# A change to a kernel

A Trainium2 kernel in raw Bass. Each change is traced through the code before it is run; then its result is given, and at the end why.

## The inputs

From the reference program:

~~~python
D_MODEL = 1024
BATCH = 1
SEQ = 128
DEPTH = 2
DEC_BATCH = 1
DEC_SEQ = 512
PAST_LEN = 128
GRID_W = 64
EPS = 1e-6
GLA_HEADS = 4
GLA_DK = 64
GLA_DV = 128
GLA_LOWRANK = 16
GLA_TAU = 16.0
GLA_CHUNK = 64
GLA_QK = GLA_HEADS * GLA_DK
GLA_V = GLA_HEADS * GLA_DV
POOL_GROUPS = 4
POOL_GROUP_DIM = 128
POOL_WINDOWS = (2, 4, 8, 16)
POOL_DIM = POOL_GROUPS * POOL_GROUP_DIM
IN0_DIM = 2 * GLA_QK + 2 * GLA_V + 2 * GLA_LOWRANK + POOL_DIM
MIX0_DIM = GLA_V + POOL_DIM
ATT_HEADS = 16
ATT_KV_HEADS = 4
ATT_HD = 64
ATT_WINDOW = 128
ATT_BLOCK = 128
ROPE_THETA = 10000.0
IN1_DIM = (ATT_HEADS + 2 * ATT_KV_HEADS) * ATT_HD
PEER_HEADS = 8
PEER_NKEYS = 128
PEER_N = PEER_NKEYS * PEER_NKEYS
PEER_QDIM = 256
PEER_HALF = PEER_QDIM // 2
PEER_TOPK = 16
PEER_TOK_BLOCK = 128
kernel_name = 'hybrid_flow_ctx_prefix_step'
~~~

The reference program's inputs, by name, type and shape:

~~~text
x_prompt: float32 [1, 128, 1024]
x_sample: float32 [1, 512, 1024]
state_l0_gla: float32 [1, 2, 4, 64, 128]
cache_l1_k: float32 [1, 128, 4, 64]
cache_l1_v: float32 [1, 128, 4, 64]
c: float32 [1, 1024]
c_ctx: float32 [1024]
l0_w_mod: float32 [1024, 6144]
l0_b_mod: float32 [6144]
l0_norm1: float32 [1024]
l0_w_in: float32 [1024, 2080]
l0_w_alpha_f: float32 [16, 256]
l0_b_alpha_f: float32 [256]
l0_w_alpha_b: float32 [16, 256]
l0_b_alpha_b: float32 [256]
l0_gla_norm: float32 [128]
l0_pool_w: float32 [4, 128, 128]
l0_pool_scale: float32 [512]
l0_w_out: float32 [1024, 1024]
l0_norm2: float32 [1024]
l0_peer_wq: float32 [1024, 2048]
l0_peer_keys: float32 [8, 2, 128, 128]
l0_peer_u: float32 [16384, 1024]
l0_peer_v: float32 [16384, 1024]
l1_w_mod: float32 [1024, 6144]
l1_b_mod: float32 [6144]
l1_norm1: float32 [1024]
l1_w_in: float32 [1024, 1536]
l1_q_norm: float32 [64]
l1_k_norm: float32 [64]
l1_sink: float32 [16]
l1_w_out: float32 [1024, 1024]
l1_norm2: float32 [1024]
l1_peer_wq: float32 [1024, 2048]
l1_peer_keys: float32 [8, 2, 128, 128]
l1_peer_u: float32 [16384, 1024]
l1_peer_v: float32 [16384, 1024]
~~~

## The kernel

This version passes the check below. Parts that the changes do not touch are left out, as marked.

~~~python
from contextlib import ExitStack
import numpy as np
import concourse.bass as bass
from concourse import mybir
F32 = mybir.dt.float32
I32 = mybir.dt.int32
U32 = mybir.dt.uint32
U8 = mybir.dt.uint8
ALU = mybir.AluOpType
ACT = mybir.ActivationFunctionType
AX = mybir.AxisListType
P = 128
D = 1024
DK = D // P
PROMPT_TILES = 1
LATENT_TILES = 4
# ... lines 17 to 27 left out
QH, KVH, HD = 16, 4, 64
IN1 = (QH + 2 * KVH) * HD
GRID_W = 64
PH, NKEYS, TOPK = 8, 128, 16
SLOTS = PH * TOPK
RING = 8
MODW = 6 * D
def decay_constants():
# ... lines 36 to 53 left out
    return (np.ascontiguousarray(sums.transpose(2, 0, 1, 3)) * scale,
            np.ascontiguousarray(key.transpose(1, 0, 2)) * scale,
            np.ascontiguousarray(masks.transpose(2, 0, 1, 3)))
def pool_constants():
# ... lines 58 to 73 left out
    return np.ascontiguousarray(out.transpose(2, 0, 1, 3))
def rope_constants():
    half = HD // 2
    inv = (1.0 / (np.float32(10000.0) ** (np.arange(0, half, 2, dtype=np.float32) / half))).astype(np.float32)
# ... lines 78 to 83 left out
    shape = (LATENT_TILES, P, HD)
    return np.ascontiguousarray(np.stack([np.concatenate(cos, -1).reshape(shape), np.concatenate(sin, -1).reshape(shape)])
# ... lines 86 to 124 left out
class Stage:
    def __init__(self, core, tag, units=0, rate=None):
        self.core, self.tag, self.stack, self.sems = core, tag, ExitStack(), []
        self.units = units
        self.rate, self.on_pe = rate if rate else (0.0, None)
    def __enter__(self):
        self.stack.__enter__()
        self.base = self.core.bg.goal if self.core.bg else 0
        if self.rate:
            self.core.bg.on_pe = self.on_pe
# ... lines 135 to 141 left out
    def tick(self, name, eng, unit):
        if self.core.bg and self.rate:
            self.core.bg.upto(name, eng, self.base + int(unit * self.rate))
    def sb(self, name, shape, dt=F32):
        return self.stack.enter_context(self.core.nc.sbuf_tensor(f"{self.tag}_{name}", shape, dt))
    def ps(self, name, shape):
        return self.stack.enter_context(self.core.nc.psum_tensor(f"{self.tag}_{name}", shape, F32))
# ... lines 149 to 151 left out
class Order:
    def __init__(self, eng, sem):
        self.eng, self.sem, self.n = eng, sem, 0
    def __call__(self, ins):
        ins.then_inc(self.sem, 1)
        self.n += 1
        self.eng.wait_ge(self.sem, self.n)
def broadcast_row(row):
    return row.partition_broadcast(P)
def cond_of(tiles):
    return 0 if tiles[0] < PROMPT_TILES else 1
def modulation_stage(core, layer, tag, rate=None):
# ... lines 164 to 166 left out
    with Stage(core, tag, CHUNKS, rate) as s:
# ... lines 168 to 181 left out
        def _(sp):
# ... lines 183 to 185 left out
            wv = a[f"l{layer}_w_mod"].rearrange("(k p) n -> p k n", p=P)
            bias = a[f"l{layer}_b_mod"]
            for n in range(CHUNKS + 2):
                if n >= 2:
                    sp.wait_ge(add_done, n - 1)
                    sp.dma_start(core.env["mods"][:, layer * MODW + (n - 2) * CH:layer * MODW + (n - 1) * CH],
# ... lines 192 to 208 left out
        def _(dve):
# ... lines 210 to 213 left out
            nc.vector.tensor_tensor(act_c[:], cond[:], gate[:], ALU.mult).then_inc(silu_done, 1)
            for n in range(CHUNKS):
                dve.wait_ge(mm_done, n + 1)
                dve.wait_ge(b_in[n % 2], n // 2 * 16 + 16)
                nc.vector.tensor_tensor(m[:, n % 2, :], m[:, n % 2, :], ps[0:2, n % 2, :], ALU.add).then_inc(add_done, 1)
# ... lines 219 to 242 left out
def norm_stage(core, tag, tiles, layer, norm, which, hT, rate=None):
# ... lines 244 to 247 left out
    base = layer * MODW + which * 3 * D
    with Stage(core, tag, NT, rate) as s:
        gain = s.sb("gain", [P, D])
        ma = s.sb("scale", [P, D])
        mb = s.sb("shift", [P, D])
        junk = s.sb("junk", [P, D])
        ss = s.sb("ss", [P, NT])
        ps = s.ps("ps", [P, 2, D])
# ... lines 256 to 260 left out
        def _(sp):
            sp.dma_start(gain[:], broadcast_row(norm)).then_inc(mod_in, 16)
            sp.dma_start(ma[:], broadcast_row(env["mods"][c, base + D:base + 2 * D])).then_inc(mod_in, 16)
            sp.dma_start(mb[:], broadcast_row(env["mods"][c, base:base + D])).then_inc(mod_in, 16)
# ... lines 265 to 280 left out
        def _(dve):
            order = Order(dve, dve_order)
            dve.wait_ge(mod_in, 48)
            order(nc.vector.scalar_tensor_tensor(ma[:], ma[:], 1.0, gain[:], ALU.add, ALU.mult))
            dve.wait_ge(sq_done, 1)
            nc.vector.tensor_scalar(ss[:], ss[:], 1.0 / D, EPS, ALU.mult, ALU.add).then_inc(mean_done, 1)
            dve.wait_ge(sqrt_done, 1)
            order(nc.vector.reciprocal(ss[:], ss[:]))
            for i, t in enumerate(tiles):
                order(nc.vector.scalar_tensor_tensor(h[:, t, :], x[:, t, :], ss[:, i:i + 1], ma[:], ALU.mult, ALU.mult))
                nc.vector.tensor_tensor(h[:, t, :], h[:, t, :], mb[:], ALU.add).then_inc(h_done, 1)
# ... lines 292 to 302 left out
def projection_stage(core, tag, NT, hT, w_dram, n_out, chunk, out, rate=None):
# ... lines 304 to 346 left out
def output_stage(core, tag, tiles, layer, rows, w_dram, rate=None):
# ... lines 348 to 351 left out
    base = layer * MODW + 2 * D
    with Stage(core, tag, 2 * NT, rate) as s:
        w = s.sb("w", [P, DK, D])
        g = s.sb("gate", [P, D])
        rT = s.sb("rT", [P, min(2, NT), DK, P])
        tmp = s.sb("tmp", [P, D])
        pt = s.ps("pt", [P, D])
        po = s.ps("po", [P, 2, D])
# ... lines 360 to 363 left out
        def _(sp):
            sp.dma_start(w[:], w_dram.rearrange("(k p) n -> p k n", p=P)).then_inc(w_in, 16)
            sp.dma_start(g[:], broadcast_row(env["mods"][c, base:base + D])).then_inc(g_in, 16)
# ... lines 367 to 400 left out
        def _(dve):
            dve.wait_ge(g_in, 16)
            for t in range(NT):
# ... lines 404 to 407 left out
                nc.vector.tensor_tensor(tmp[:], po[:, t % 2, :], g[:], ALU.mult).then_inc(gated, 1)
                dve.wait_ge(gated, t + 1)
                xt = x[:, tiles[t], :]
                nc.vector.tensor_tensor(xt, xt, tmp[:], ALU.add).then_inc(added, 1)
                s.tick("vector", dve, 2 * t + 2)
def decay_stage(core, tag, tiles, pr, la, st, wsum_key, rate=None):
# ... lines 414 to 416 left out
    with Stage(core, tag, NT, rate) as s:
# ... lines 418 to 518 left out
        def _(dve):
# ... lines 520 to 527 left out
            for t in range(NT):
# ... lines 529 to 532 left out
                nc.vector.tensor_tensor(ku[:], kx[:], k_rows, ALU.mult).then_inc(ku_done, 1)
# ... lines 534 to 543 left out
            for i in range(LATENT_TILES - 1):
                for d, (src, dst) in enumerate(((i, i + 1), (LATENT_TILES - 1 - i, LATENT_TILES - 2 - i))):
                    for hh in range(2):
                        j = 2 * d + hh
                        order(nc.vector.scalar_tensor_tensor(st[:, d, dst, hh, :], st[:, d, src, hh, :],
                                                             eb[:, src, j:j + 1],
                                                             cs[:, src, j, :], ALU.mult, ALU.add))
def gla_stage(core, tag, tiles, pr, la, st, mix, rate=None):
# ... lines 552 to 554 left out
    HALVES = 2
# ... lines 556 to 560 left out
    with Stage(core, tag, UN * BATCHES, rate) as s:
# ... lines 562 to 591 left out
        def _(pe):
            pe.wait_ge(const_in, 48)
            for n in range(UN):
                t, half = divmod(n, HALVES)
                if n:
                    pe.wait_ge(e_done, 2 * n)
                if half == 0:
# ... lines 599 to 602 left out
                for d in range(2):
                    if d:
                        pe.wait_ge(e_done, 2 * n + 1)
                    for c in range(2):
                        mm = nc.tensor.matmul(pd[:, c * 512:(c + 1) * 512], la[:, t, d * QK + half * P:d * QK + (half + 1) * P],
# ... lines 608 to 610 left out
                for jb in range(BATCHES):
# ... lines 612 to 622 left out
                    for j in range(jb * BATCH, min(SC, (jb + 1) * BATCH)):
                        for hh in range(2):
                            lo = 64 * hh
                            if j == 0:
                                keys, queries = qkT[lo:lo + 64, 2 + half, :], qkT[lo:lo + 64, half, :]
# ... lines 628 to 634 left out
                if half == 0 and t:
                    pe.wait_ge(mix_done, t)
                for hh in range(2):
                    head, lo = 2 * half + hh, 64 * hh
                    mm = nc.tensor.matmul(po[:, hh, half * DV:(half + 1) * DV], sc[:, hh, :], pr[:, t, V0 + head * DV:V0 + (head + 1) * DV],
                                          start=True, stop=not latent)
                    if latent:
                        for d in range(2):
                            mm = nc.tensor.matmul(po[:, hh, half * DV:(half + 1) * DV], qe[lo:lo + 64, d, LEVELS, :],
                                                  st[lo:lo + 64, d, t, half, :], start=False, stop=(d == 1))
                mm.then_inc(o_mm, 1)
        @block.scalar
        def _(act):
            for n in range(UN):
                t, half = divmod(n, HALVES)
                if half == 0:
# ... lines 651 to 662 left out
                if half == 1:
# ... lines 664 to 671 left out
        def _(dve):
# ... lines 673 to 675 left out
            for n in range(UN):
                t, half = divmod(n, HALVES)
# ... lines 678 to 680 left out
                qq = qkT[:, half, :].unsqueeze(1).to_broadcast([P, SL, P])
                kk = qkT[:, 2 + half, :].unsqueeze(1).to_broadcast([P, SL, P])
                for d in range(2):
                    dve.wait_ge(e_done, 2 * n + d + 1)
                    nc.vector.tensor_tensor(qe[:, d], e[:, d], qq, ALU.mult).then_inc(qe_done, 1)
                    dve.wait_ge(qe_done, 2 * n + d + 1)
                    nc.vector.tensor_tensor(ke[:, d], e[:, d], kk, ALU.mult).then_inc(ke_done, 1)
                for j in range(SC):
# ... lines 689 to 692 left out
                    if j == 0:
                        x = nc.vector.tensor_scalar(sc[:], src, 2.0, None, ALU.mult)
# ... lines 695 to 703 left out
                if half == 1:
                    dve.wait_ge(sq_done, t + 1)
                    order(nc.vector.tensor_reduce(ss[:], sq[:].rearrange("p (h v) -> p h v", h=HEADS0), AX.X, ALU.add))
                    nc.vector.tensor_scalar(ss[:], ss[:], 1.0 / DV, EPS, ALU.mult, ALU.add).then_inc(mean_done, 1)
# ... lines 708 to 710 left out
                    order(nc.vector.tensor_tensor(sg[:], sg[:], pr[:, t, R0:R0 + VW], ALU.mult))
                    sg3 = sg[:].rearrange("p (h v) -> p h v", h=HEADS0)
                    order(nc.vector.tensor_tensor(sg3, sg3, gn[:].unsqueeze(1).to_broadcast([P, HEADS0, DV]), ALU.mult))
# ... lines 714 to 716 left out
                    order(nc.vector.tensor_tensor(sq[:].rearrange("p (hf b v) -> p hf b v", hf=2, b=2), po_heads, rstd, ALU.mult))
                    nc.vector.tensor_tensor(mix[:, tiles[t], 0:VW], sq[:], sg[:], ALU.mult).then_inc(mix_done, 1)
def pool_stage(core, tag, tiles, pr, mix, rate=None):
# ... lines 720 to 722 left out
    with Stage(core, tag, NT, rate) as s:
# ... lines 724 to 728 left out
        py = s.ps("py", [P, 2, VW])
# ... lines 730 to 769 left out
        def _(dve):
            dve.wait_ge(const_in, 48)
            for t in range(NT):
                dve.wait_ge(y_mm, t + 1)
                nc.vector.tensor_tensor(mix[:, tiles[t], VW:], py[:, t % 2, :], psc[:], ALU.mult).then_inc(y_done, 1)
                s.tick("vector", dve, t + 1)
def qk_stage(core, tag, tiles, which, pr, qT, kT, vc, rate=None):
# ... lines 777 to 783 left out
    with Stage(core, tag, 2 * NT, rate) as s:
# ... lines 785 to 830 left out
        def _(dve):
            order = Order(dve, dve_order)
            dve.wait_ge(const_in, 32 if prompt else 80 if cache else 48)
            for t, lt in enumerate(which):
# ... lines 835 to 838 left out
                order(nc.vector.tensor_reduce(ss[:], sq3, AX.X, ALU.add))
                nc.vector.tensor_scalar(ss[:], ss[:], 1.0 / HD, EPS, ALU.mult, ALU.add).then_inc(mean_done, 1)
                dve.wait_ge(sqrt_done, t + 1)
                order(nc.vector.reciprocal(ss[:], ss[:]))
                order(nc.vector.tensor_tensor(qk, qk, ss[:].unsqueeze(2).to_broadcast([P, QKH, HD]), ALU.mult))
                order(nc.vector.tensor_tensor(qk[:, 0:QH], qk[:, 0:QH], gain[:, 0:1, :].to_broadcast([P, QH, HD]), ALU.mult))
                order(nc.vector.tensor_tensor(qk[:, QH:], qk[:, QH:], gain[:, 1:2, :].to_broadcast([P, KVH, HD]), ALU.mult))
                if not prompt:
                    for x2 in range(2):
# ... lines 848 to 850 left out
                        order(nc.vector.tensor_tensor(part(t23, x2), part(qk, 1 - x2),
                                                      sin.to_broadcast([P, QKH, 2, HD // 4]), ALU.mult))
                    order(nc.vector.tensor_tensor(qk, qk, rope[:, 0, lt:lt + 1, :].to_broadcast([P, QKH, HD]), ALU.mult))
                    order(nc.vector.tensor_tensor(qk, qk, t23, ALU.add))
# ... lines 855 to 885 left out
def attention_stage(core, tag, tiles, which, pr, qT, kT, vc, rows, rate=None):
# ... lines 887 to 900 left out
    with Stage(core, tag, UN, rate) as s:
# ... lines 902 to 980 left out
        def _(dve):
            order = Order(dve, dve_order)
            dve.wait_ge(const_in, 32)
            for n in range(UN + 2):
                if n < UN:
# ... lines 986 to 992 left out
                    nc.vector.tensor_tensor_reduce(sc[:, n % 2, 0:w], pscore[:, n % 2, 0:w],
                                                   win[:, m0:m0 + len(keys), :].rearrange("p t n -> p (t n)"), 1.0,
                                                   sink[:, head:head + 1], ALU.add, ALU.max,
                                                   mx[:, n % 2:n % 2 + 1]).then_inc(max_done, 1)
                    dve.wait_ge(max_done, n + 1)
                    nc.vector.tensor_scalar(mx[:, n % 2:n % 2 + 1], mx[:, n % 2:n % 2 + 1], -1.0, None,
                                            ALU.mult).then_inc(neg_done, 1)
# ... lines 1000 to 1006 left out
                if n >= 2 and (n - 2) % QH == QH - 1:
# ... lines 1008 to 1010 left out
                    order(nc.vector.tensor_tensor(den[:, t % 2], den[:, t % 2], es[:, t % 2], ALU.add))
                    order(nc.vector.reciprocal(den[:, t % 2], den[:, t % 2]))
                    nc.vector.tensor_tensor(rows[:, tiles[which[t]], :].rearrange("p (h d) -> p h d", d=HD), po[:],
                                            den[:, t % 2].unsqueeze(2).to_broadcast([P, QH, HD]), ALU.mult).then_inc(row_done, 1)
                if n >= 2:
                    s.tick("vector", dve, n - 1)
def query_stage(core, tag, NT, layer, hT, qT, rate=None):
# ... lines 1018 to 1021 left out
    with Stage(core, tag, HC, rate) as s:
# ... lines 1023 to 1027 left out
        wv = a[f"l{layer}_peer_wq"].rearrange("(k p) n -> p k n", p=P)
# ... lines 1029 to 1056 left out
def select_stage(core, tag, tile, at, layer, qT, experts, gates, rate=None):
# ... lines 1058 to 1060 left out
    with Stage(core, tag, 21, rate) as s:
# ... lines 1062 to 1079 left out
        def _(sp):
            sp.dma_start(keys[:], a[f"l{layer}_peer_keys"]).then_inc(keys_in, 16)
            sp.dma_start(iota[:], a["k_iota"]).then_inc(keys_in, 16)
        @block.tensor
        def _(pe):
            pe.wait_ge(keys_in, 32)
            for n in range(HC):
                mm = nc.tensor.matmul(pscore[:, n, :], qT[:, n, at * P:(at + 1) * P], keys[:, n, :], start=True, stop=True)
            mm.then_inc(s_mm, 1)
            for u in range(21):
                s.tick("tensor", pe, u + 1)
        @block.scalar
        def _(act):
            for u in range(14):
                s.tick("scalar", act, u + 1)
            act.wait_ge(shifted, 1)
            nc.scalar.activation(ts[:], ts[:], ACT.Exp).then_inc(exp_done, 1)
        @block.vector
        def _(dve):
            order = Order(dve, dve_order)
            unit = [0]
            def tick():
                unit[0] += 1
                s.tick("vector", dve, unit[0])
            def top16(rows, count, val, idx, left):
                for step in range(5):
                    for j in range(count):
                        if step == 0:
                            x = nc.vector.max(val[:, j, 0:8], rows(j))
                        elif step == 1:
                            x = nc.vector.max_index(idx[:, j, 0:8], val[:, j, 0:8], rows(j))
                        elif step == 2:
                            x = nc.vector.match_replace(left(j), val[:, j, 0:8], rows(j), LOW)
                        elif step == 3:
                            x = nc.vector.max(val[:, j, 8:16], left(j))
                        else:
                            x = nc.vector.max_index(idx[:, j, 8:16], val[:, j, 8:16], left(j))
                    order(x)
                    tick()
            dve.wait_ge(s_mm, 1)
            top16(lambda j: pscore[:, j, :], HC, vals, i1, lambda j: rest[:, j, :])
            va = vals[:].rearrange("p (h c) k -> p h c k", c=2)
            ia = idxf[:].rearrange("p (h c) k -> p h c k", c=2)
            cand4 = cand[:].rearrange("p h (x y) -> p h x y", x=TOPK)
            cand24 = cand2.rearrange("p h (x y) -> p h x y", x=TOPK)
            shape = [P, PH, TOPK, TOPK]
            nc.vector.tensor_copy(idxf[:], i1[:])
            order(nc.vector.tensor_tensor(cand4, va[:, :, 0, :].unsqueeze(3).to_broadcast(shape),
                                          va[:, :, 1, :].unsqueeze(2).to_broadcast(shape), ALU.add))
            tick()
            top16(lambda j: cand[:, j, :], PH, ts, tp, lambda j: cand2[:, j, :])
            nc.vector.tensor_single_scalar(tu[:], tp[:], 4, ALU.logical_shift_right)
            order(nc.vector.tensor_single_scalar(tp[:], tp[:], 15, ALU.bitwise_and))
            nc.vector.tensor_copy(pa[:, 0], tu[:])
            order(nc.vector.tensor_copy(pa[:, 1], tp[:]))
            dve.wait_ge(keys_in, 32)
            order(nc.vector.tensor_copy(gs[:], ts[:, :, 0]))
            nc.vector.tensor_tensor(ts[:], ts[:], gs[:].unsqueeze(2).to_broadcast([P, PH, TOPK]), ALU.subtract).then_inc(shifted, 1)
            for half in range(2):
                order(nc.vector.tensor_tensor(cand[:].rearrange("p h (k y) -> p (h k) y", k=TOPK),
                                              iota[:].unsqueeze(1).to_broadcast([P, SLOTS, TOPK]),
                                              pa[:, half].rearrange("p h k -> p (h k)").unsqueeze(2).to_broadcast([P, SLOTS, TOPK]),
                                              ALU.is_equal))
                tick()
                order(nc.vector.tensor_tensor(cand24, cand4, ia[:, :, half, :].unsqueeze(2).to_broadcast(shape), ALU.mult))
                tick()
                order(nc.vector.tensor_reduce(ef[:, half], cand24, AX.X, ALU.add))
                tick()
            order(nc.vector.scalar_tensor_tensor(experts[:, tile, :], ef[:, 0].rearrange("p h k -> p (h k)"), float(NKEYS),
                                                 ef[:, 1].rearrange("p h k -> p (h k)"), ALU.mult, ALU.add))
            dve.wait_ge(exp_done, 1)
            order(nc.vector.tensor_reduce(gs[:], ts[:], AX.X, ALU.add))
            order(nc.vector.reciprocal(gs[:], gs[:]))
            nc.vector.tensor_tensor(gates[:, tile, :].rearrange("p (h k) -> p h k", h=PH), ts[:],
                                    gs[:].unsqueeze(2).to_broadcast([P, PH, TOPK]), ALU.mult).then_inc(core.bg.selected, 1)
def places_on_pe(count):
    return [r for r in range(RING) if r * count // RING != (r + 1) * count // RING]
class Experts:
    LOOP_PLACES = places_on_pe(5)
    LAG = {"vector": 0, "scalar": 1, "tensor": 3}
    TURN_BEHIND = 3
    ADD_BEHIND = 2
    def __init__(self, core, mem):
        nc = core.nc
        self.core, self.goal, self.limit, self.first, self.added, self.ended, self.opened = core, 0, 0, 0, 0, 0, 0
        self.done = {"vector": 0, "scalar": 0, "tensor": 0}
# ... lines 1166 to 1172 stand in the diff
        self.diag = mem.sb("diag", [P, RING, P])
        self.zero = mem.sb("zero", [P, P])
        self.g2 = mem.sb("g2", [P, D])
        self.py = mem.stack.enter_context(nc.psum_tensor("sum_rows", [P, D], F32))
        new = lambda name: nc.alloc_semaphore(f"experts_{name}")
        self.selected = new("selected")
        self.hc_done, self.dot_done = new("hc_done"), new("dot_done")
        self.cleared, self.tile_done = new("cleared"), new("tile_done")
# ... lines 1181 to 1187 stand in the diff
            self.owners.append("tensor" if n % RING in self.on_pe else "vector")
    def gather_all(self):
        core, nc = self.core, self.core.nc
        @core.block.gpsimd
        def _(pool):
            for q, (layer, t) in enumerate(self.sequence):
# ... lines 1194 to 1214 stand in the diff
            self.add_row(dve, *divmod(n, RING), self.last_add)
            self.last_add = divmod(n, RING)
    def weigh(self, act, rnd, r, layer, diagonal):
        nc = self.core.nc
        n = rnd * RING + r
        act.wait_ge(self.dot_done, n + 1)
        nc.scalar.activation(self.wt[:, r:r + 1], self.wt[:, r:r + 1], ACT.Gelu_apprx_tanh).then_inc(self.gelu_done, 1)
        act.wait_ge(self.gelu_done, n + 1)
        gate = self.gates[:].rearrange("p t k -> p (t k)")[:, bass.ds((rnd - layer * TILES * (SLOTS // RING)) * RING + r, 1)]
        nc.scalar.activation(self.wt[:, r:r + 1], self.wt[:, r:r + 1], ACT.Copy, scale=gate).then_inc(self.wt_done, 1)
        if diagonal:
# ... lines 1226 to 1237 stand in the diff
        if not isinstance(q, int) or q:
            dve.wait_ge(self.dot_done, q * SLOTS)
        nc.vector.tensor_copy(self.hc[:], self.core.env["h"][:, bass.ds(t, 1), :].rearrange("p o d -> p (o d)")).then_inc(self.hc_done, 1)
        dve.wait_ge(self.hc_done, q + 1)
    def clear_sum(self, dve, q):
        nc = self.core.nc
        if not isinstance(q, int) or q:
            dve.wait_ge(self.tile_done, q)
        nc.vector.memset(self.yv[:], 0.0).then_inc(self.cleared, 1)
        dve.wait_ge(self.cleared, q + 1)
    def open_sum(self, pe, q):
        nc = self.core.nc
        if isinstance(q, int) and q == 0:
            pe.wait_ge(self.zero_done, 1)
        else:
            pe.wait_ge(self.tile_done, q)
        for c in range(DK):
            nc.tensor.matmul(self.py[:, c * P:(c + 1) * P], self.zero[:], self.zero[:], start=(c * P % 512 == 0), stop=False,
                             skip_group_check=True)
    def close_sum(self, pe):
        nc = self.core.nc
        for c in range(DK):
            mm = nc.tensor.matmul(self.py[:, c * P:(c + 1) * P], self.zero[:], self.zero[:], start=False, stop=True,
                                  skip_group_check=True)
        mm.then_inc(self.sum_done, 1)
    def end_tile(self, dve, q, t, last_add):
        nc = self.core.nc
        x = self.core.env["x"][:, bass.ds(t, 1), :].rearrange("p o d -> p (o d)")
        dve.wait_ge(self.sum_done, q + 1)
        if last_add:
            dve.wait_ge(self.used[last_add[1]], last_add[0] + 2)
        nc.vector.tensor_tensor(self.yv[:], self.yv[:], self.py[:], ALU.add).then_inc(self.order, 1)
        dve.wait_ge(self.order, 2 * q + 1)
        nc.vector.tensor_tensor(self.yv[:], self.yv[:], self.g2[:], ALU.mult).then_inc(self.order, 1)
        dve.wait_ge(self.order, 2 * q + 2)
        nc.vector.tensor_tensor(x, x, self.yv[:], ALU.add).then_inc(self.tile_done, 1)
    def prepare(self):
        nc, block = self.core.nc, self.core.block
        @block.vector
        def _(dve):
            nc.vector.memset(self.zero[:], 0.0).then_inc(self.zero_done, 1)
            for r in range(RING):
                dve.sem_inc(self.used[r], 1)
    def load_gate(self, layer, c):
        core, nc = self.core, self.core.nc
        core.meet()
        with Stage(core, f"g2_{layer}_{c}") as s:
            g_in = s.sem("g_in")
            base = layer * MODW + 5 * D
            @core.block.sync
            def _(sp):
                sp.dma_start(self.g2[:], broadcast_row(core.env["mods"][c, base:base + D])).then_inc(g_in, 16)
                sp.wait_ge(g_in, 16)
    def engine(self, name):
        return {"vector": self.core.block.vector, "scalar": self.core.block.scalar, "tensor": self.core.block.tensor}[name]
    def allow(self, tiles):
        self.limit = tiles * SLOTS
    def turn_tile(self, dve, q):
        if self.ended < q:
            self.end_tile(dve, q - 1, self.sequence[q - 1][1], self.last_add)
            self.ended = q
        self.last_add = None
        self.clear_sum(dve, q)
        self.opened = q + 1
    def add_up_to(self, dve, goal):
        for n in range(self.added, goal):
            self.add_slot(dve, n)
        self.added = max(self.added, goal)
    def step(self, name, eng, n):
        rnd, r = divmod(n, RING)
        q, at = divmod(n, SLOTS)
        layer, t = self.sequence[q]
        if name == "vector":
            if at == 0:
                self.take_h(eng, q, t)
            self.dot(eng, rnd, r)
            if at == self.TURN_BEHIND:
                self.turn_tile(eng, q)
            self.add_up_to(eng, max(q * SLOTS, n - 1) if at >= self.TURN_BEHIND else min(q * SLOTS, n - 1))
        elif name == "scalar":
            self.weigh(eng, rnd, r, layer, self.owners[n] == "tensor")
        else:
# ... lines 1320 to 1326 stand in the diff
        goal = min(goal, self.limit)
        self.own(goal)
        while self.done[name] < goal - self.LAG[name]:
            self.step(name, eng, self.done[name])
            self.done[name] += 1
    def align(self, goal):
        goal = min(goal, self.limit)
        if goal > self.goal:
            self.goal = goal
            for name in self.done:
                @self.engine(name)
                def _(eng):
                    self.upto(name, eng, goal)
    def finish(self, q):
        end = (q + 1) * SLOTS
        turned = end + self.TURN_BEHIND + 1
        if self.goal > end or (self.goal == end and self.limit > end):
            self.align(max(self.goal, turned))
            return
        whole = max(-(-self.goal // RING) * RING, q * SLOTS + RING)
        self.own(whole)
        before = self.owners.count("tensor")
        self.on_pe = self.LOOP_PLACES
        self.own(end)
        for name in self.done:
            @self.engine(name)
            def _(eng):
                while self.done[name] < whole:
                    self.step(name, eng, self.done[name])
                    self.done[name] += 1
                if name == "vector":
                    self.add_up_to(eng, whole)
                last_add = self.last_add
                if whole < end:
                    if name == "vector" and last_add:
                        eng.wait_ge(self.used[last_add[1]], last_add[0] + 2)
                    last_add = self.rounds(name, eng, whole // RING, end // RING, self.sequence[q][0], before, whole // RING) or last_add
                    if name == "tensor":
                        self.close_sum(eng)
                if name == "vector":
                    self.end_tile(eng, q, self.sequence[q][1], last_add)
                    self.ended, self.added, self.last_add = q + 1, end, None
            self.done[name] = end
        self.goal = end
    def rounds(self, name, eng, first, last, layer, before, at):
        mine = [r for r in range(RING) if r not in self.on_pe]
        with eng.Fori(first, last) as i:
            def add(r):
                if r in mine:
                    k = mine.index(r)
                    self.add_row(eng, i, r, (i, mine[k - 1]) if k else (i - 1, mine[-1]))
            for r in range(RING):
                if name == "vector":
                    self.dot(eng, i, r)
                    if r >= self.ADD_BEHIND:
                        add(r - self.ADD_BEHIND)
                    if r == RING - 1:
                        for late in range(RING - self.ADD_BEHIND, RING):
                            add(late)
# ... lines 1386 to 1392 stand in the diff
        n = SLOTS // RING
        before = self.owners.count("tensor")
        self.on_pe = self.LOOP_PLACES
        self.own(last * SLOTS)
        for name in self.done:
            @self.engine(name)
            def _(eng):
                with eng.Fori(first, last) as q:
                    if name == "vector":
                        self.take_h(eng, q, q - back)
                        self.clear_sum(eng, q)
                    if name == "tensor":
                        self.open_sum(eng, q)
                    last_add = self.rounds(name, eng, q * n, (q + 1) * n, self.sequence[first][0], before, first * n)
                    if name == "vector":
                        self.end_tile(eng, q, q - back, last_add)
                    if name == "tensor":
                        self.close_sum(eng)
            self.done[name] = last * SLOTS
        self.goal = self.limit = last * SLOTS
def layer0_mixer(core, tag, tiles, rates):
    env, a = core.env, core.a
    NT = len(tiles)
    with Stage(core, f"{tag}_mix") as m:
        pr = m.sb("pr", [P, NT, IN0])
        with Stage(core, f"{tag}_mixh") as t:
            hT = t.sb("hT", [P, DK, NT * P])
            norm_stage(core, f"{tag}_norm", tiles, 0, a["l0_norm1"], 0, hT, rates["norm"])
            projection_stage(core, f"{tag}_in", NT, hT, a["l0_w_in"], IN0, IN0 // 5, pr, rates["in"])
        with Stage(core, f"{tag}_gla") as t:
            la = t.sb("la", [P, NT, 2 * QK])
            st = t.sb("st", [P, 2, NT, 2, DV])
            with Stage(core, f"{tag}_wk") as u:
                wk = u.sb("wk", [P, 2, P])
                decay_stage(core, f"{tag}_decay", tiles, pr, la, st, wk, rates["decay"])
            gla_stage(core, f"{tag}_gla", tiles, pr, la, st, env["h"], rates["gla"])
        pool_stage(core, f"{tag}_pool", tiles, pr, env["h"], rates["pool"])
def layer1_rows(core, tag, tiles, pr, rates):
    a = core.a
    NT = len(tiles)
    with Stage(core, f"{tag}_atth") as t:
        hT = t.sb("hT", [P, DK, NT * P])
        norm_stage(core, f"{tag}_norm", tiles, 1, a["l1_norm1"], 0, hT, rates["norm"])
        projection_stage(core, f"{tag}_in", NT, hT, a["l1_w_in"], IN1, IN1 // 4, pr, rates["in"])
def turned_queries(pr):
    return pr[:, :, 0:QH * HD].rearrange("p t (j n) -> p t j n", j=QH // 2)
def queries(core, tag, tiles, layer, qT, rates):
    a = core.a
    NT = len(tiles)
    with Stage(core, f"{tag}_h") as t:
        hT = t.sb("hT", [P, DK, NT * P])
        norm_stage(core, f"{tag}_pnorm", tiles, layer, a[f"l{layer}_norm2"], 1, hT, rates["norm"])
        query_stage(core, f"{tag}_query", NT, layer, hT, qT, rates["query"])
def first_experts(core, tag, tile, layer, rates):
    bg = core.bg
    output_stage(core, f"{tag}_out", [tile], layer, core.env["h"], core.a[f"l{layer}_w_out"], rates["out"])
    with Stage(core, f"{tag}q") as q:
        qT = q.sb("qT", [P, 2 * PH, P])
        queries(core, tag, [tile], layer, qT, rates)
        select_stage(core, f"{tag}_select", tile, 0, layer, qT, bg.experts, bg.gates, rates["select"])
def other_experts(core, tag, tiles, layer, q0, rates):
    bg = core.bg
    bg.allow(q0 + 1)
    output_stage(core, f"{tag}_out", tiles, layer, core.env["h"], core.a[f"l{layer}_w_out"], rates["out"])
    with Stage(core, f"{tag}q") as q:
        qT = q.sb("qT", [P, 2 * PH, len(tiles) * P])
        queries(core, tag, tiles, layer, qT, rates)
        for i, t in enumerate(tiles):
            select_stage(core, f"{tag}_select{t}", t, i, layer, qT, bg.experts, bg.gates, rates["select" if i else "first select"])
            bg.allow(q0 + 2 + i)
NO_ROWS = dict.fromkeys(("norm", "in", "decay", "gla", "pool", "out", "query", "select", "qk", "attend"))
PE_0, PE_2, PE_4, PE_6, PE_8 = (places_on_pe(n) for n in (0, 2, 4, 6, 8))
PROMPT_RATES = {"norm": (7.0, PE_4), "in": (3.0, PE_2), "qk": (7.5, PE_4), "attend": (2.0, PE_2), "out": (6.0, PE_2),
                "query": (1.3, PE_0), "select": (1.7, PE_8)}
MIXER_RATES = {"norm": (2.0, PE_4), "in": (1.6, PE_0), "decay": (4.0, PE_4), "gla": (1.6, PE_8), "pool": (2.0, PE_2),
               "out": (2.0, PE_0), "query": (0.8, PE_0), "select": (1.5, PE_8)}
LATENT_RATES = {"norm": (6.0, PE_4), "in": (3.0, PE_0), "qk": (5.5, PE_4), "attend": (1.6, PE_2), "out": (5.5, PE_0),
                "query": (3.0, PE_0), "first select": (1.4, PE_8), "select": (1.8, PE_8)}
def program(nc, a):
    prompt, latents = list(range(PROMPT_TILES)), list(range(PROMPT_TILES, TILES))
    first, others = latents[0], latents[1:]
    mods = nc.dram_tensor("mods", (2, 2 * MODW), F32).ap()
    with ExitStack() as outer:
        meeting = outer.enter_context(nc.semaphore("meeting"))
        core = Core(nc, a, outer.enter_context(nc.Block()), meeting)
        mem = outer.enter_context(Stage(core, "core"))
        env = core.env = {"mods": mods}
        modulation_stage(core, 0, "mod0")
        core.env.update(x=mem.sb("x", [P, TILES, D]), h=mem.sb("h", [P, TILES, D]), ident=mem.sb("ident", [P, P]))
        load_stage(core)
        bg = Experts(core, mem)
        core.bg = bg
        bg.prepare()
        bg.gather_all()
        layer0_mixer(core, "p0", prompt, NO_ROWS)
        first_experts(core, "p0", 0, 0, NO_ROWS)
        bg.load_gate(0, 0)
        bg.allow(1)
        layer0_mixer(core, "s0", latents, MIXER_RATES)
        first_experts(core, "s0a", first, 0, MIXER_RATES)
        bg.finish(0)
        bg.load_gate(0, 1)
        other_experts(core, "s0b", others, 0, 1, LATENT_RATES)
        modulation_stage(core, 1, "mod1", (4.0, PE_0))
        with Stage(core, "p1_att") as m:
            pr = m.sb("pr", [P, PROMPT_TILES, IN1])
            layer1_rows(core, "p1", prompt, pr, PROMPT_RATES)
            qT, kT, vc = turned_queries(pr), m.sb("kT", [P, KVH, PROMPT_TILES, P]), None
            qk_stage(core, "p1_qk", prompt, [0], pr, qT, kT, vc, PROMPT_RATES["qk"])
            attention_stage(core, "p1_attend", prompt, [0], pr, qT, kT, vc, env["h"], PROMPT_RATES["attend"])
        first_experts(core, "p1", 0, 1, PROMPT_RATES)
        with Stage(core, "s1_att") as m:
            pr = m.sb("pr", [P, LATENT_TILES, IN1])
            qT, kT, vc = turned_queries(pr), m.sb("kT", [P, KVH, LATENT_TILES + 1, P]), m.sb("vc", [P, KVH * HD])
            half = LATENT_TILES // 2
            bg.allow(TILES + 1)
            bg.finish(half)
            core.meet()
            layer1_rows(core, "s1a", latents[:half], pr, LATENT_RATES)
            qk_stage(core, "s1a_qk", latents, list(range(half)), pr, qT, kT, vc, LATENT_RATES["qk"])
            attention_stage(core, "s1a_attend", latents, [0], pr, qT, kT, vc, env["h"], PROMPT_RATES["attend"])
            first_experts(core, "s1a", first, 1, PROMPT_RATES)
            bg.finish(LATENT_TILES)
            bg.load_gate(1, 0)
            bg.allow(TILES + 2)
            layer1_rows(core, "s1b", latents[half:], pr[:, half:, :], LATENT_RATES)
            qk_stage(core, "s1b_qk", latents, list(range(half, LATENT_TILES)), pr, qT, kT, vc, LATENT_RATES["qk"])
            attention_stage(core, "s1b_attend", latents, list(range(1, LATENT_TILES)), pr, qT, kT, vc, env["h"],
                            LATENT_RATES["attend"])
        bg.finish(TILES)
        bg.load_gate(1, 1)
        other_experts(core, "s1b", others, 1, 6, LATENT_RATES)
        q = bg.goal // SLOTS
        bg.finish(q)
        bg.tiles(q + 1, 2 * TILES)
        core.meet()
        store_stage(core)
def store_stage(core):
    a, env = core.a, core.env
    with Stage(core, "store") as s:
        stored = s.sem("stored")
        @core.block.sync
        def _(sp):
            sp.dma_start(a["out_prompt"].rearrange("o p d -> p (o d)"), env["x"][:, 0, :]).then_inc(stored, 16)
            sp.dma_start(a["out_sample"].rearrange("o (t p) d -> p (o t) d", p=P), env["x"][:, 1:TILES, :]).then_inc(stored, 16)
            sp.wait_ge(stored, 32)
_PLAIN = ["x_prompt", "x_sample", "state_l0_gla", "cache_l1_k", "cache_l1_v", "c", "c_ctx", "l0_w_mod", "l0_b_mod",
          "l0_norm1", "l0_w_in", "l0_w_alpha_f", "l0_b_alpha_f", "l0_w_alpha_b", "l0_b_alpha_b", "l0_gla_norm",
          "l0_pool_w", "l0_pool_scale", "l0_w_out", "l0_norm2", "l0_peer_wq", "l1_w_mod", "l1_b_mod", "l1_norm1",
          "l1_w_in", "l1_q_norm", "l1_k_norm", "l1_sink", "l1_w_out", "l1_norm2", "l1_peer_wq"]
_OUTS = {"out_prompt": (1, P, D), "out_sample": (1, LATENT_TILES * P, D), "out_state": (1, 2, HEADS0, DKH, DV),
         "out_k": (1, P, KVH, HD), "out_v": (1, P, KVH, HD)}
def host_arrays(inputs):
    arrays = {n: np.ascontiguousarray(inputs[n]) for n in _PLAIN}
# ... lines 1547 to 1553 stand in the diff
    win = window_constants()
    none = np.zeros((P, 1, P), np.float32)
    arrays["k_window"] = np.ascontiguousarray(np.concatenate([win, none, win[:, 0:2], none], 1))
    arrays["k_ident"] = np.eye(P, dtype=np.float32)
    arrays["k_iota"] = np.tile(np.arange(TOPK, dtype=np.float32), (P, 1))
    return arrays
def kernel(**inputs):
    import concourse.bacc as _bacc
    from concourse.bass_utils import run_bass_kernel_spmd as _run
    nc = _bacc.Bacc("TRN2", target_bir_lowering=False, num_devices=1)
    given = host_arrays(inputs)
    arrays, a = {}, {}
    for name, v in given.items():
        arrays[f"in_{name}"] = v
        a[name] = nc.dram_tensor(f"in_{name}", v.shape, mybir.dt.from_np(v.dtype), kind="ExternalInput").ap()
    for name, shape in _OUTS.items():
        a[name] = nc.dram_tensor(name, shape, F32, kind="ExternalOutput").ap()
    program(nc, a)
    r = _run(nc, [arrays], core_ids=[0])
    return tuple(r.results[0][name] for name in _OUTS)
~~~

## The check

Each version is built for the chip and then run in the instruction-level simulator with its race detector on. The run must end, and the outputs must be finite and agree with the reference within bounds. A version can fail by a data race, a semaphore race, a deadlock, NaN or inf, wrong values, a read of memory that it has not written, or a refusal by the build. The simulator fills memory that was never written with NaN and refuses most reads of bytes that still belong to an earlier tile. The race detector takes semaphore waits and drains, with what follows from them, as order. Queue order serves between TensorE's matmuls and transposes, except in the row-tile case below; on another engine it does not order a compute instruction's write after an earlier compute instruction's read, whatever the distance. It also counts as data races, when nothing orders them, two engines on one PSUM bank and 32-partition quadrant, reads included; two matmuls from different row tiles of one tiling mode into one bank and quadrant; and two Pool instructions in which different Q7 cores both read or both write the same 16 partitions, the cores being counted from each operand's start partition. A wait on an engine's compute instruction covers its earlier compute instructions. Most reads of SBUF or PSUM bytes last written under another tensor's name are refused, padding included.

## Change 1, to the kernel above

~~~diff
--- before.py
+++ after.py
@@ -1166,7 +1166,8 @@
         self.sequence = [(layer, t) for layer in range(2) for t in range(TILES)]
         self.experts = mem.sb("experts", [P, TILES, SLOTS], I32)
         self.gates = mem.sb("gates", [P, TILES, SLOTS])
-        self.ring = mem.sb("ring", [P, RING, 2 * D])
+        self.u_ring = mem.sb("u_ring", [P, RING, D])
+        self.v_ring = mem.sb("v_ring", [P, RING, D])
         self.hc = mem.sb("hc", [P, D])
         self.yv = mem.sb("yv", [P, D])
         self.wt = mem.sb("wt", [P, RING])
@@ -1181,7 +1182,8 @@
         self.gelu_done, self.wt_done, self.diag_done = new("gelu_done"), new("wt_done"), new("diag_done")
         self.used = [new(f"used{r}") for r in range(RING)]
         self.sum_done, self.order, self.zero_done = new("sum_done"), new("order"), new("zero_done")
-        self.row_in = [new(f"row_in{r}") for r in range(RING)]
+        self.u_in = [new(f"u_in{r}") for r in range(RING)]
+        self.v_in = [new(f"v_in{r}") for r in range(RING)]
         self.owners, self.on_pe, self.last_add = [], places_on_pe(4), None
     def own(self, goal):
         for n in range(len(self.owners), goal):
@@ -1194,21 +1196,27 @@
                 pool.wait_ge(self.selected, q + 1)
                 for n in range(SLOTS):
                     rnd, r = divmod(q * SLOTS + n, RING)
+                    row = bass.IndirectOffsetOnAxis(ap=self.experts[:, t, n:n + 1], axis=0)
+                    if q or n >= RING:
+                        pool.wait_ge(self.dot_done, q * SLOTS + n - RING + 1)
+                    nc.gpsimd.indirect_dma_start(self.u_ring[:, r, :], None, core.a[f"l{layer}_peer_u"], row
+                                                 ).then_inc(self.u_in[r], 16)
                     pool.wait_ge(self.used[r], rnd + 1)
-                    nc.gpsimd.indirect_dma_start(self.ring[:, r, :], None, core.a[f"l{layer}_uv"],
-                                                 bass.IndirectOffsetOnAxis(ap=self.experts[:, t, n:n + 1], axis=0)
-                                                 ).then_inc(self.row_in[r], 16)
+                    nc.gpsimd.indirect_dma_start(self.v_ring[:, r, :], None, core.a[f"l{layer}_peer_v"], row
+                                                 ).then_inc(self.v_in[r], 16)
     def dot(self, dve, rnd, r):
         nc = self.core.nc
-        dve.wait_ge(self.row_in[r], rnd * 16 + 16)
-        nc.vector.tensor_tensor_reduce(self.ring[:, r, 0:D], self.ring[:, r, 0:D], self.hc[:], 1.0, 0.0, ALU.mult, ALU.add,
+        dve.wait_ge(self.used[r], rnd + 1)
+        dve.wait_ge(self.u_in[r], rnd * 16 + 16)
+        nc.vector.tensor_tensor_reduce(self.u_ring[:, r, :], self.u_ring[:, r, :], self.hc[:], 1.0, 0.0, ALU.mult, ALU.add,
                                        self.wt[:, r:r + 1]).then_inc(self.dot_done, 1)
     def add_row(self, dve, rnd, r, before):
         nc = self.core.nc
         dve.wait_ge(self.wt_done, rnd * RING + r + 1)
         if before:
             dve.wait_ge(self.used[before[1]], before[0] + 2)
-        nc.vector.scalar_tensor_tensor(self.yv[:], self.ring[:, r, D:], self.wt[:, r:r + 1], self.yv[:], ALU.mult, ALU.add
+        dve.wait_ge(self.v_in[r], rnd * 16 + 16)
+        nc.vector.scalar_tensor_tensor(self.yv[:], self.v_ring[:, r, :], self.wt[:, r:r + 1], self.yv[:], ALU.mult, ALU.add
                                        ).then_inc(self.used[r], 1)
     def add_slot(self, dve, n):
         if self.owners[n] == "vector":
@@ -1226,12 +1234,13 @@
             act.wait_ge(self.wt_done, n + 1)
             nc.scalar.activation(self.diag[:, r, :], self.core.env["ident"][:], ACT.Copy, scale=self.wt[:, r:r + 1]
                                  ).then_inc(self.diag_done, 1)
-    def sum_rows(self, pe, r, count):
+    def sum_rows(self, pe, rnd, r, count):
         nc = self.core.nc
         pe.wait_ge(self.diag_done, count)
+        pe.wait_ge(self.v_in[r], rnd * 16 + 16)
         for c in range(2):
             mm = nc.tensor.matmul(self.py[:, c * 512:(c + 1) * 512], self.diag[:, r, :],
-                                  self.ring[:, r, D + c * 512:D + (c + 1) * 512], start=False, stop=False, skip_group_check=True)
+                                  self.v_ring[:, r, c * 512:(c + 1) * 512], start=False, stop=False, skip_group_check=True)
         mm.then_inc(self.used[r], 1)
     def take_h(self, dve, q, t):
         nc = self.core.nc
@@ -1320,7 +1329,7 @@
             if at == 0:
                 self.open_sum(eng, q)
             if self.owners[n] == "tensor":
-                self.sum_rows(eng, r, self.owners[:n + 1].count("tensor"))
+                self.sum_rows(eng, rnd, r, self.owners[:n + 1].count("tensor"))
             if at == SLOTS - 1:
                 self.close_sum(eng)
     def upto(self, name, eng, goal):
@@ -1386,7 +1395,7 @@
                 elif name == "scalar":
                     self.weigh(eng, i, r, layer, r in self.on_pe)
                 elif r in self.on_pe:
-                    self.sum_rows(eng, r, (i - at) * len(self.on_pe) + before + self.on_pe.index(r) + 1)
+                    self.sum_rows(eng, i, r, (i - at) * len(self.on_pe) + before + self.on_pe.index(r) + 1)
         return (last - 1, mine[-1]) if mine else None
     def tiles(self, first, last):
         back = first - self.sequence[first][1]
@@ -1547,7 +1556,8 @@
     for layer in range(2):
         keys = np.asarray(inputs[f"l{layer}_peer_keys"])
         arrays[f"l{layer}_peer_keys"] = np.ascontiguousarray(keys.transpose(3, 0, 1, 2).reshape(P, 2 * PH, NKEYS))
-        arrays[f"l{layer}_uv"] = np.concatenate([np.asarray(inputs[f"l{layer}_peer_u"]), np.asarray(inputs[f"l{layer}_peer_v"])], 1)
+        for half in ("u", "v"):
+            arrays[f"l{layer}_peer_{half}"] = np.ascontiguousarray(inputs[f"l{layer}_peer_{half}"])
     arrays["k_level_sums"], arrays["k_key_sums"], arrays["k_level_masks"] = decay_constants()
     arrays["k_pool"] = pool_constants()
     arrays["k_rope"] = rope_constants()
~~~

### Trace

1. The hunks in order.
 - `ring` [P, 8, 2048] F32 becomes `u_ring` and `v_ring`, each [P, 8, 1024] F32.
 - Eight `row_in` semaphores become eight `u_in` and eight `v_in`.
 - `gather_all`: one indirect DMA per slot becomes two. The u gather waits on `dot_done`, the v gather on `used[r]`.
 - `dot`: waits on `used[r]` and `u_in[r]`, and works in place on `u_ring`.
 - `add_row`: gains a wait on `v_in[r]` and reads `v_ring`.
 - `sum_rows`: takes `rnd`, waits on `v_in[r]`, and feeds `v_ring` to the PE.
 - `step` and `rounds`: pass `rnd` or `i`.
 - `host_arrays`: `l{layer}_uv` becomes `l{layer}_peer_u` and `l{layer}_peer_v`.

2. Space and semaphore count. The old ring took 8 x 2048 x 4 = 65536 bytes per partition. The new pair takes 2 x 32768 = 65536, so there is no growth. The experts object gains 8 semaphores, giving 16 row semaphores, 8 `used` and 11 single ones, 35 in all. The Trainium skill's overview gives 256 per core. Some `Stage` lines are left out, but an increase of 8 is small against that.

3. Can a u gather overwrite a row that is still being used? The wait is `pool.wait_ge(self.dot_done, q * SLOTS + n - RING + 1)`. For absolute slot 8 (q=0, n=8) it is 1, so dot 0 has completed. For q=0, n=127 it is 120, so dots 0 to 119 are done, and slot 119 is the previous owner of place 7. For q=1, n=0 the value is 121, and dot 120 owned place 0. For q=9, n=127 it is 1272, dot 1271 again being place 7. The only reader and writer of `u_ring[r]` besides the DMA is that dot, which carries `.then_inc(self.dot_done, 1)` itself. For q=0, n<8 there is no previous user, and `selected >= 1` stands in front.

4. Can a v gather overwrite a row too early? `used[r]` starts at 1 from `prepare`, then rises by one per round. The wait `used[r] >= rnd + 1` is 1 in round 0, already met. In round 1 it is 2, raised by the consumer of round 0. In round 159 it is 160. The consumer is either `scalar_tensor_tensor` on DVE or the second of two matmuls. The increment on the second covers the first, since matmuls complete in program order.

5. The removed `row_in` wait used to carry more than the data: row n arrived only after `used[r]`, so dot n was also ordered behind the readers of `wt[:, r]` and `diag[:, r, :]`. A u gather no longer waits on `used`. Does dot n now overwrite `wt[:, r]` while add n-8 or the diagonal of n-8 still reads it? Dot now has its own `dve.wait_ge(self.used[r], rnd + 1)`. In round 1, place 3, it needs `used[3] >= 2`. If slot 3 was DVE-owned, the add that read `wt` is complete. If it was PE-owned, the matmul waited on `diag_done`, so the activation that read `wt` is complete as well. The writer of `diag[:, r, :]` for slot 11 waits on `dot_done >= 12`, whose dot waited on the matmul of slot 3. The old chain is rebuilt whole by that one line.

6. Do the data waits count right? Each u gather adds 16 to `u_in[r]`; dot in round k waits for 16k+16: 16 at k=0, 1296 at k=80, 2560 at k=159. `v_in[r]` follows the same formula in `add_row` and `sum_rows`. The Trainium skill's DMA page warns that two DMAs in flight on one semaphore can satisfy a wait early. For `u_in[r]`, gather n+8 is issued only after dot n, which itself waited for gather n in full. For `v_in[r]`, gather n+8 follows `used[r]`, raised by a consumer that waited for `v_in[r]`. One DMA is in flight per semaphore, so no wait can be met by another DMA's partial increments.

7. Semaphore races on `used[r]`, now waited on by both Pool and DVE at `rnd + 1`. The next increment comes from a consumer of slot n, which needs `wt_done` after dot n (behind DVE's wait) and `v_in[r]` from gather n (behind Pool's wait). Both waits therefore precede it. The `dot_done` increments all come from DVE in sequence, and Pool's wait is a monotone threshold.

8. Deadlock: Pool's queue is in order, so u gather n+1 sits behind the v wait of slot n. Take slot 8. U gather 8 needs dot 0, then v gather 8 needs `used[0] >= 2`, hence consumer 0. That consumer needs v gather 0, issued long before, and `wt_done >= 1`. DVE reaches add 0 before dot 8: in `rounds`, add r follows dot r+2, with the last ones flushed at r=7. In `step`, adds trail by one, or wait until `at == 3` at a turn. At the turn for q=1, dots 128 to 131 are issued before `clear_sum`. They need consumers 120 to 123; consumers on DVE up to 127 were already issued when `bg.finish(0)` returned. Dot 131 does not need consumer 127. The PE consumers of 120 to 127 need only their diagonals and v rows. V gather 127 needs consumer 119, and `selected` for tile 1 is waited on after that issue. The old combined gather needed the same consumer n-8 before dot n, so no new edge closes a cycle.

9. Does a later select overwrite `experts[:, t, :]` while a v gather still reads its offsets? Layer 1 tile 0 is selected after `bg.finish(0)`, tile 1 after `bg.finish(half)` with half=2, and tiles 2 to 4 after `bg.finish(LATENT_TILES)`. For DVE-owned slots DVE waited on `v_in`. For PE-owned slots the PE waited on it, and `end_tile` waits on `sum_done`, raised by a later PE matmul. In the path that aligns to `turned`, the turn runs `end_tile` for the finished tile too. The offset reads are behind the new write.

10. Operands and shapes. `self.u_ring[:, r, :]` and `self.v_ring[:, r, :]` are [128, 1024] destinations. Column slices of 512 for `v_ring` fit one PSUM bank each, F32, on the banks as before. The old host concatenation on axis 1 supplied 1024 + 1024 columns indexed by expert, so each separate table has rows of 1024. Both gathers use the same `row` on axis 0. The names match: `peer_{half}` gives `peer_u` and `peer_v`, and neither is in `_PLAIN`.

11. Loops and callers. In `rounds`, `i` is absolute (`whole // RING`, or `q * n` in `tiles`), so `i * 16 + 16` for q=9 ends at 2560. `sum_rows` has two call sites and both pass the round. No printed line still names `self.ring`, `row_in` or `_uv`.

12. Weighing. No fault was found on any place. The riskiest new access is the dot that writes `wt[:, r]` after its row arrived without any wait on the previous consumer; `dve.wait_ge(self.used[r], rnd + 1)` in `dot` closes it. The early u gather is closed by the `dot_done` threshold, and the v readers by `v_in[r]`. The arithmetic is unchanged, so the forecast is a pass.

Verdict before the run: it passes the check (chance of passing: 93 in 100).

### Result

The version passed the check. It also gave the right result on a Trainium2 chip.

## Why change 1 passed

A near version failed with a data race:

~~~text
RaceCondition: Single-core race (core 0)
WRITE(core_wt) without proper synchronization with prior op READ(core_wt) which is Activation instruction #718, but this WRITE is only synchronized with Activation instructions through #715.
Prior Instruction I-17312 : ACT Activation wait:S[experts_wt_done]>=228 out=[dt.float32@core_diag_set+384:[[1024, 128], [1, 128]]] in=[dt.float32@core_ident_set:[[128, 128], [1, 128]], 0, dt.float32@core_wt_set+3:[[8, 128], [1, 1]], 0] func=ActivationFunctionType.Copy  update:S[experts_diag_done]++1
[cut]
~~~

From that version to this one:

~~~diff
--- before.py
+++ after.py
@@ -1207,4 +1207,5 @@
     def dot(self, dve, rnd, r):
         nc = self.core.nc
+        dve.wait_ge(self.used[r], rnd + 1)
         dve.wait_ge(self.u_in[r], rnd * 16 + 16)
         nc.vector.tensor_tensor_reduce(self.u_ring[:, r, :], self.u_ring[:, r, :], self.hc[:], 1.0, 0.0, ALU.mult, ALU.add,
~~~

The easiest place to break is `wt[:, r]`. `dot` writes it, and for a PE-owned slot the diagonal activation reads it with `scale=self.wt[:, r:r + 1]`. In the kernel before the change, the single gather waited on `used[r]` and `dot` waited on `row_in[r]`, so a new dot came after the old matmul and the diagonal it had waited for. The u gather now waits only on `dot_done`, so `u_in[r]` proves nothing about that reader. `dve.wait_ge(self.used[r], rnd + 1)` puts the order back: `used[r]` rises after the matmul, which waited on `diag_done`.

The near version lacks that line. Its message names a write of `core_wt` against activation I-17312, which waits for `wt_done` >= 228 and reads `core_wt_set+3` into `core_diag_set+384`. That is slot 227, place 3, round 28. The message does not print the write; it is likely dot 235. Its u gather waits for `dot_done` >= 228, which shows only that dot 227 is done, not that the diagonal is built. The write was synchronized only through activation #715, and the reader is #718.

The deciding rule is the message's: a write needs semaphore order after another engine's read. The chip also gave the right result for this version; the near version on a chip is not run.

The trace in hindsight. The forecast was right. Step 5 decided it: it asked what the removed wait had also ordered, and followed `used[r]` back through the matmul and `diag_done` to the reader of `wt`, the pair in the near version's message. One phrase in step 8 is false: "In `step`, adds trail by one". After dot n, `add_up_to(eng, ... n - 1)` stops at slot n-2, so adds trail by two; the deadlock argument stands, since dot n needs consumer n-8. Among the other numbers, 35 semaphores and waits of 121, 1272 and 2560 recount correctly. Step 2 left the `Stage` semaphores unseen; the build's success settles that. The pass also agrees with step 9 on the offset reads.

To carry over. When one gather is split in two and one half gets an earlier wait, list every buffer the old wait ordered beyond the gathered row, here `wt` and `diag`, and find the line that now orders each.
